# A change to a kernel

A Trainium2 kernel in raw Bass. Each change is traced through the code before it is run; then its result is given, and at the end why.

## The inputs

From the reference program:

~~~python
D_MODEL = 1024
BATCH = 1
SEQ = 512
DEPTH = 1
DEC_BATCH = 1
DEC_SEQ = 256
PAST_LEN = 128
GRID_W = 64
EPS = 1e-6
POOL_WIDTH = D_MODEL // 2
POOL_WINDOWS = (2, 4, 8, 16)
POOL_GROUPS = len(POOL_WINDOWS)
POOL_GROUP_DIM = POOL_WIDTH // POOL_GROUPS
HEAD_DIM = 64
N_Q_HEADS = 8
N_KV_HEADS = 2
GQA_GROUP = N_Q_HEADS // N_KV_HEADS
ATTN_WIDTH = N_Q_HEADS * HEAD_DIM
KV_WIDTH = N_KV_HEADS * HEAD_DIM
MIX_WIDTH = POOL_WIDTH + ATTN_WIDTH
IN_WIDTH = POOL_WIDTH + ATTN_WIDTH + 2 * KV_WIDTH
ROPE_HALF = HEAD_DIM // 2
ROPE_THETA = 10000.0
ATTN_SCALE = 1.0 / math.sqrt(HEAD_DIM)
Q_BLOCK = 128
PEER_HEADS = 8
PEER_NKEYS = 128
PEER_EXPERTS = PEER_NKEYS * PEER_NKEYS
PEER_KEY_DIM = 256
PEER_HALF = PEER_KEY_DIM // 2
PEER_TOPK = 16
PEER_CHUNK = 128
kernel_name = "hymba_pool_gqa_peer_encoder"
_drawn_inputs = setup_inputs
def setup_inputs(seed: int = 0) -> dict:
    key = jax.random.key(seed)
    ks = jax.random.split(key, 15)
    f32 = jnp.float32
    nrm = lambda k, shape, s: jax.random.normal(k, shape, f32) * s
    return {
        "x_prompt": nrm(ks[0], (BATCH, SEQ, D_MODEL), 1.0),
        "x_sample": nrm(ks[1], (DEC_BATCH, DEC_SEQ, D_MODEL), 1.0),
        "norm1_g": 1.0 + nrm(ks[2], (DEPTH, D_MODEL), 0.02),
        "w_in": nrm(ks[3], (DEPTH, D_MODEL, IN_WIDTH), D_MODEL ** -0.5),
        "pool_w": nrm(ks[4], (DEPTH, POOL_GROUPS, POOL_GROUP_DIM, POOL_GROUP_DIM), POOL_GROUP_DIM ** -0.5),
        "pool_scale": 1.0 + nrm(ks[5], (DEPTH, POOL_WIDTH), 0.02),
        "q_norm_g": 1.0 + nrm(ks[6], (DEPTH, HEAD_DIM), 0.02),
        "k_norm_g": 1.0 + nrm(ks[7], (DEPTH, HEAD_DIM), 0.02),
        "w_out": nrm(ks[8], (DEPTH, MIX_WIDTH, D_MODEL), MIX_WIDTH ** -0.5),
        "norm2_g": 1.0 + nrm(ks[9], (DEPTH, D_MODEL), 0.02),
        "peer_wq": nrm(ks[10], (DEPTH, D_MODEL, PEER_HEADS * PEER_KEY_DIM), D_MODEL ** -0.5),
        "peer_subkeys": nrm(ks[11], (DEPTH, PEER_HEADS, 2, PEER_NKEYS, PEER_HALF), PEER_HALF ** -0.5),
        "peer_u": nrm(ks[12], (DEPTH, PEER_EXPERTS, D_MODEL), D_MODEL ** -0.5),
        "peer_v": nrm(ks[13], (DEPTH, PEER_EXPERTS, D_MODEL), PEER_HEADS ** -0.5),
    }
def setup_inputs(seed=0):
    import zlib
    import numpy as np
    out = dict(_drawn_inputs(seed))
    spreads = {}
    factors = {'norm1_g': 2.779, 'pool_scale': 8.216, 'q_norm_g': 8.0, 'k_norm_g': 8.0, 'norm2_g': 21.362}
    for name, (base, spread) in spreads.items():
        noise = np.random.default_rng([zlib.crc32(name.encode()), seed]).standard_normal(out[name].shape)
        drawn = base * np.exp(spread * noise) if base else spread * noise
        out[name] = __import__('jax').numpy.asarray(drawn.astype(out[name].dtype))
    for name, factor in factors.items():
        out[name] = (out[name] * factor).astype(out[name].dtype)
    return out
~~~

## The kernel

This version passes the check below. Parts that the changes do not touch are left out, as marked.

~~~python
import numpy as np
from contextlib import ExitStack
import concourse.bass as bass
from concourse import mybir
P = 128
D = 1024
KD = D // P
SEQ_TILES = ((0, 4), (4, 2))
TT = 6
TOK = TT * P
HALF = TOK // 2
WC = 256
N_WIN, N_WOUT, HEADS = 5, 4, 8
# ... lines 14 to 17 left out
NK = 128
# ... lines 19 to 23 left out
DT = 4
NDEN, NSPA = DT * P, (TT - DT) * P
BLK = 32
NBLK = NDEN // BLK
SG = 4
NG_DEN = NDEN // SG
CH = 8
RING = 6
DOTS = 2 * NK
SBUF0 = 16512
ITEMS = 2 * DOTS
PARTS = 8 * 15
def group_slab(g):
    return 8 + g * 107 // NG_DEN
# ... lines 38 to 44 stand in the diff
    return (NK - CH + i) % NK
GELU_LATE = min(e for e in range(NK) if items_by(e) >= DOTS) + 2
class Steps:
    def __init__(self, eng, sem):
        self.eng, self.sem, self.n = eng, sem, 0
    def did(self, instruction):
        instruction.then_inc(self.sem, 1)
        self.n += 1
        return self.n
    def settle(self):
        self.eng.wait_ge(self.sem, self.n)
    def step(self, instruction):
        self.did(instruction)
        self.settle()
    def rewind(self):
        self.settle()
        self.eng.sem_inc(self.sem, -self.n)
        self.n = 0
def build(nc, io):
    F32, F32R, U32 = mybir.dt.float32, mybir.dt.float32r, mybir.dt.uint32
    ALU, ACT, AX = mybir.AluOpType, mybir.ActivationFunctionType, mybir.AxisListType
    ds = bass.ds
    ctx = ExitStack()
    with ctx:
        def sb(name, words, dt=F32):
            return ctx.enter_context(nc.sbuf_tensor(name, [P, words], dt))
        def sem(name):
            return ctx.enter_context(nc.semaphore(name))
# ... lines 73 to 79 left out
        A_ = at("arena_a", 24576, 17664)
        B_ = at("arena_b", 42240, 5760)
        KV_ = at("keys_values", 48000, 3840, F32R)
        vecs = at("vecs", 51840, 20)
        ident = at("ident", 51864, P)
        iota = at("iota", 51992, P)
        poolw = at("poolw", 52120, 4 * P)
        st = at("stats", 52632, 384)
# ... lines 88 to 97 left out
        ps = ctx.enter_context(nc.psum_tensor("ps", [P, 8, 512], F32))
        def view(buf, at, *shape):
            n = int(np.prod(shape))
            v = buf[:, at:at + n]
            if len(shape) == 2:
                return v.rearrange("p (a b) -> p a b", a=shape[0])
            if len(shape) == 3:
                return v.rearrange("p (a b c) -> p a b c", a=shape[0], b=shape[1])
            if len(shape) == 4:
                return v.rearrange("p (a b c d) -> p a b c d", a=shape[0], b=shape[1], c=shape[2])
            return v
        FTh, FTl = view(FTh_, 0, KD, TOK), view(FTl_, 0, KD, TOK)
        Wr, Wh, Wl = (view(w, 0, 2, KD, WC) for w in (Wr_, Wh_, Wl_))
        g1, g2, pool_scale = vecs[:, 0:8], vecs[:, 8:16], vecs[:, 16:20]
# ... lines 112 to 119 stand in the diff
        skT = view(A_, 15360, 16, P)
        xst = view(A_, 6144, KD, TOK)
# ... lines 122 to 127 stand in the diff
        kTh, kTl = KV_[:, 0:TOK], KV_[:, TOK:2 * TOK]
        Vh, Vl = view(KV_, 2 * TOK, TT, 192), view(KV_, 2 * TOK + TT * 192, TT, 192)
        Vh2, Vl2 = (v.rearrange("p t (a b) -> p t a b", a=3)[:, :, 0:3:2, :] for v in (Vh, Vl))
        cos = view(B_, 5376, TT, 2, 16)
        sin = view(B_, 5568, TT, 2, 16)
# ... lines 133 to 139 stand in the diff
        FDh, FDl = view(FTh_, 0, KD, NDEN), view(FTl_, 0, KD, NDEN)
        FSh, FSl = view(FTh_, KD * NDEN, KD, NSPA), view(FTl_, KD * NDEN, KD, NSPA)
        xg = view(A_, 10240, 2, D)
        g2r = B_[:, 4736:5760]
        s_early = view(A_, 0, HEADS, 2, 256)
        s_sb = view(A_, 4096, 2, 4, 256)
# ... lines 146 to 151 left out
        ur = [view(w, a, KD, P) for w, a in ((A_, 12288), (Wr_, 2048), (Wr_, 3072))]
# ... lines 153 to 155 left out
        oh_g = view(A_, 15360, 4, SG, P)
        Gst = view(A_, 0, 2, NK, BLK)
        s_in = view(A_, 9216, 2, 2, P)
        gel = view(B_, 0, 3, NDEN)
        s_cut = view(B_, 1536, 2, P)
        comb, comb_cut = B_[:, 1792:1928], B_[:, 1936:2072]
        sv = view(B_, 2080, 2, TOPK)
        sif = view(B_, 2112, 4, 2, TOPK)
        jf = view(B_, 2240, 2, 4, TOPK)
        CV = view(B_, 2368, HEADS, TOPK)
        IDX = view(B_, 2496, 2, P)
        CE = view(B_, 2752, HEADS, TOPK)
        par = view(B_, 2880, 2, 3, P)
        eq = view(B_, 3648, 4, TOPK, TOPK)
# ... lines 170 to 174 left out
        vr = view(A_, 0, 4, D)
        vh = view(vh_, 0, 4, D)
        vl = [b[:, D * i:D * i + D] for b in (vla_, vlb_) for i in range(2)]
        G2 = [view(b, a, NBLK, CH, BLK) for b, a in ((B_, 1536), (Gb_, 0))]
        gel2 = view(Wr_, 0, 4, NDEN)
        gel_kept = [gel2[:, i, :] for i in range(4)] + [gel[:, i, :] for i in (1, 2, 0)] + [poolw[:, :]]
        Aw = view(A_, 12288, 2, NDEN)
        Ah, Al = view(Wl_, 0, 2, NDEN), view(Wl_, 1024, 2, NDEN)
        yf = view(yf_, 0, DT, D)
        small_in = sem("small_in")
        xt_in = [sem(f"xt_in{i}") for i in range(KD)]
        vec_in, xr_in, sk_in = sem("vec_in"), sem("xr_in"), sem("sk_in")
        x_in = [sem(f"x_in{t}") for t in range(TT)]
        w_in = [sem(f"w_in{i}") for i in range(2)]
        band_in = [sem(f"band_in{i}") for i in range(2)]
# ... lines 190 to 199 stand in the diff
        y_mm, y_ev = sem("y_mm"), sem("y_ev")
        sq2, var2, root2, rstd2_ok, xs_act, xs_dve, xn_tr, xn_hi, xn_lo = (
            sem(n) for n in ("sq2", "var2", "root2", "rstd2_ok", "xs_act", "xs_dve", "xn_tr", "xn_hi", "xn_lo"))
        y_out, y_in = sem("y_out"), sem("y_in")
        qp_mm, qp_ev, s_mm, s_ev = (sem(n) for n in ("qp_mm", "qp_ev", "s_mm", "s_ev"))
        s_out = [sem(f"s_out{i}") for i in range(2)]
        g2_in, xg_ok = sem("g2_in"), sem("xg_ok")
        u_in = [sem(f"u_in{i}") for i in range(3)]
        u_hi, u_lo, h_mm, gelu_ok = (sem(n) for n in ("u_hi", "u_lo", "h_mm", "gelu_ok"))
        gel_out = [sem(f"gel_out{i}") for i in range(3)]
        s_load = [sem(f"s_load{i}") for i in range(2)]
        s_read, oh2_ok, oh1_ok, ohg_ok, g_mm, g_ev = (
            sem(n) for n in ("s_read", "oh2_ok", "oh1_ok", "ohg_ok", "g_mm", "g_ev"))
        g_out = [sem(f"g_out{i}") for i in range(2)]
        ce_ok, ce_exp, gate_ok, gts_ok, par_tr, par_ev = (
            sem(n) for n in ("ce_ok", "ce_exp", "gate_ok", "gts_ok", "par_tr", "par_ev"))
        ids_ok = [sem(f"ids_ok{i}") for i in range(2)]
        row_in = [sem(f"row_in{i}") for i in range(RING)]
        item_ok, hid_gelu = sem("item_ok"), sem("hid_gelu")
        v_in = [sem(f"v_in{i}") for i in range(4)]
        gel_in = [sem(f"gel_in{i}") for i in range(4)]
        G_in = [sem(f"G_in{i}") for i in range(2)]
        a_mul, a_hi, a_lo, v_hi, v_lo, a_mm, acc_done, acc_ev, done = (
            sem(n) for n in ("a_mul", "a_hi", "a_lo", "v_hi", "v_lo", "a_mm", "acc_done", "acc_ev", "done"))
        dve_step, zero_v = sem("dve_step"), sem("zero_v")
# ... lines 225 to 228 left out
        softmax_step = {t: topk_slab(30 * i + 29) + 1 for i, t in enumerate(topk_tiles)}
# ... lines 230 to 237 left out
        x_tiles = [io["x_prompt"][0, P * t:P * t + P, :] for t in range(4)] + \
                  [io["x_sample"][0, P * t:P * t + P, :] for t in range(2)]
        out_tiles = [io["y_prompt"][0, P * t:P * t + P, :] for t in range(4)] + \
                    [io["y_sample"][0, P * t:P * t + P, :] for t in range(2)]
        smalls = [(ident[:, :], io["ident"]), (iota[:, :], io["iota"]),
# ... lines 243 to 250 stand in the diff
            nc.tensor.matmul(out, lh, rh, start=first, stop=False)
            nc.tensor.matmul(out, lh, rl, start=False, stop=False)
            return nc.tensor.matmul(out, ll, rh, start=False, stop=last)
        block = ctx.enter_context(nc.Block())
        @block.sync
        def _(sp):
            def load_xt(k):
                sp.dma_start(xst[:, k, :], io["xT"][:, k, :]).then_inc(xt_in[k], 16)
            def load_w(n, slot):
                sp.dma_start(Wr[:, slot, :, :], io["w_all"][ds(n, 1), :, :, :].squeeze(0)).then_inc(w_in[slot], 16)
            sp.dma_start(vecs[:, :], io["vecs"]).then_inc(vec_in, 16)
# ... lines 262 to 265 left out
            for t in range(TT):
                sp.dma_start(y[:, t, :], x_tiles[t]).then_inc(x_in[t], 16)
            for dst, src in smalls:
                sp.dma_start(dst, src).then_inc(small_in, 16)
            for gi in range(2):
                sp.dma_start(band[:, gi, :, :], io["band"][gi]).then_inc(band_in[gi], 16)
# ... lines 272 to 274 left out
            for gi in range(2, 4):
                sp.wait_ge(pool_mm, 2 * (gi - 1))
                sp.dma_start(band[:, gi % 2, :, :], io["band"][gi]).then_inc(band_in[gi % 2], 16)
# ... lines 278 to 325 left out
            v_first = group_slab(8 * NBLK - 9) + 6
            for e in range(NK):
                for q in parts_in(e - 1):
                    i = score_unit(q)
                    if i is not None and i + 2 < 32:
                        sp.wait_ge(s_read, i + 1)
                        load_scores(i + 2)
                if v_first <= e < v_first + 4:
# ... lines 334 to 340 stand in the diff
                        load_gates(0, piece)
                if e + 6 < NK:
                    sp.wait_ge(u_lo, e + 4)
                    load_u(e + 6)
# ... lines 345 to 376 left out
            sp.wait_ge(done, 16 * TT)
        @block.scalar
        def _(act):
            act.sem_inc(exp_ok, 3)
            act.sem_inc(z_ev, 6)
            def w_split_hi(n):
# ... lines 383 to 387 left out
                nc.scalar.activation(Wh[:, n % 2, :, :], Wr[:, n % 2, :, :], ACT.Copy).then_inc(w_hi, 1)
            w_split_hi(0)
            act.wait_ge(vec_in, 16)
            for k in range(KD):
                act.wait_ge(xt_in[k], 16)
                nc.scalar.activation(FTh[:, k, :], xst[:, k, :], ACT.Copy, scale=g1[:, k:k + 1]).then_inc(ft_hi, 1)
            w_split_hi(1)
            for t in range(TT):
# ... lines 396 to 403 left out
            def z_out(c):
                for t in range(TT):
                    if c == 3 and t == 1:
                        act.wait_ge(var10, 1)
                        nc.scalar.activation(rs10, tmp10, ACT.Sqrt).then_inc(root10, 1)
                    act.wait_ge(z_mm, 6 * c + t + 1)
                    nc.scalar.activation(z[:, t, c * WC:(c + 1) * WC], ps[:, t, 0:WC], ACT.Copy,
                                         scale=rs1[:, t:t + 1]).then_inc(z_ev, 1)
            for c in range(N_WIN):
                z_out(c)
                if c + 2 < 6:
                    w_split_hi(c + 2)
            def pooled_out(gi):
                for q, (t0, n) in enumerate(SEQ_TILES):
# ... lines 418 to 449 stand in the diff
                    act.wait_ge(pv_mm, j * NG + (u // 2 + 1))
                act.wait_ge(p_tr, j * NU + (u + 5))
                nc.scalar.activation(PTh[:, u // 2 % 2, 0:n, (u % 2) * P:(u % 2 + 1) * P],
                                     ps[:, 3 + u % 3, 0:n * P].rearrange("p (a b) -> p a b", a=n),
# ... lines 454 to 477 stand in the diff
                pair(j)
            for u in range(NU - 3, NU):
                pt_out(3, u)
            o_out(3, 0)
# ... lines 482 to 484 left out
            nc.scalar.activation(table_word, rs10[:, 0:1], ACT.Sqrt)
            for t in range(TT):
# ... lines 487 to 495 left out
            for t in (4, 0, 2):
                nc.scalar.activation(xs[:, t, :], yt(t), ACT.Copy, scale=rs2[:, t:t + 1]).then_inc(xs_act, 1)
            for i in range(16):
                k = i % 8
                act.wait_ge(xn_tr, i + 1)
                nc.scalar.activation(FSh[:, k, :] if i < 8 else FDh[:, k, :],
                                     ps[:, 4 + i % 4, 0:NSPA if i < 8 else NDEN], ACT.Copy,
                                     scale=g2[:, k:k + 1]).then_inc(xn_hi, 1)
            w_split_hi(10)
            def q_out(h, n):
                act.wait_ge(qp_mm, 4 * h + n + 1)
                dst = qpT[:, h % 2, n % 2, :]
                nc.scalar.activation(dst[:, NDEN:TOK] if n < 2 else dst[:, 0:NDEN],
                                     ps[:, n, 0:NSPA if n < 2 else NDEN], ACT.Copy).then_inc(qp_ev, 1)
            def score_out(h, i):
# ... lines 511 to 514 left out
                dst = s_sb[:, h % 2, spilled[t], :] if t in spilled else s_early[:, h, t // 4, :]
                nc.scalar.activation(dst, ps[:, b, 0:256], ACT.Copy).then_inc(s_ev, 1)
            def u_split_hi(e):
                act.wait_ge(u_in[e % 3], 16 * (e // 3 + 1))
                nc.scalar.activation(uh[e % 3], ur[e % 3], ACT.Copy).then_inc(u_hi, 1)
            for h in range(HEADS):
# ... lines 521 to 536 left out
                if h + 11 < N_W:
                    act.wait_ge(w_in[(h + 11) % 2], 16 * ((h + 11) // 2 + 1))
                    act.wait_ge(qp_mm, 4 * h + 4)
                    nc.scalar.activation(Wh[:, (h + 11) % 2, :, :], Wr[:, (h + 11) % 2, :, :],
                                         ACT.Copy).then_inc(w_hi, 1)
# ... lines 542 to 545 left out
            def gated_one_hots(g):
# ... lines 547 to 555 left out
                for n in range(SG):
                    ins = nc.scalar.activation(oh_g[:, g % 4, n, :], oh_g[:, g % 4, n, :], ACT.Relu, scale=-4.0,
# ... lines 558 to 566 left out
            def exp_of(t):
                act.wait_ge(ce_ok, softmax_tiles.index(t) + 1)
                e = gts[:, t - DT, :, :] if t >= DT else CE
                nc.scalar.activation(e, e, ACT.Exp).then_inc(ce_exp, 1)
            def v_split_hi(e):
                act.wait_ge(v_in[e % 4], 16 * (e // 4 + 1))
                nc.scalar.activation(vh[:, e % 4, :], vr[:, e % 4, :], ACT.Copy).then_inc(v_hi, 1)
            def a_split_hi(e):
                act.wait_ge(a_mul, e + 1)
                nc.scalar.activation(Ah[:, e % 2, :], Aw[:, e % 2, :], ACT.Copy).then_inc(a_hi, 1)
# ... lines 577 to 625 left out
                    gelu_hid(0)
                if e == GELU_LATE:
                    gelu_hid(1)
        @block.gpsimd
        def _(pool):
# ... lines 631 to 655 stand in the diff
                    pool.wait_ge(sum_inv, j * NU + (u + 1))
                    nc.gpsimd.tensor_tensor(Pb[:, u % 4, 0:n * P], Pb[:, u % 4, 0:n * P],
                                            rrec[:, u:u + 1].to_broadcast([P, n * P]), ALU.mult).then_inc(p_ok, 1)
            with pool.Fori(0, 4) as j:
                scale(j)
            pool.wait_ge(xn_tr, 8)
            pool.wait_ge(g2_in, 16)
            for s in range(2):
                nc.gpsimd.tensor_tensor(xg[:, s, :], xg[:, s, :], g2r, ALU.mult).then_inc(xg_ok, 1)
# ... lines 665 to 688 left out
        def _(dve):
            dve.sem_inc(o_lo, 2)
            dve.sem_inc(pt_lo, 3)
            dve.sem_inc(y_ev, 6)
            tt, ts = nc.vector.tensor_tensor, nc.vector.tensor_scalar
            steps = Steps(dve, dve_step)
            def w_split_lo(n):
                dve.wait_ge(w_hi, n + 1)
                tt(Wl[:, n % 2, :, :], Wr[:, n % 2, :, :], Wh[:, n % 2, :, :].bitcast(F32),
                   ALU.subtract).then_inc(w_lo, 1)
            def newton(r, root, a, tmp, ok):
                dve.wait_ge(root, 1)
                steps.step(nc.vector.reciprocal(r, r))
                steps.step(tt(tmp[1], r, r, ALU.mult))
                steps.step(tt(tmp[1], tmp[1], a, ALU.mult))
                steps.step(ts(tmp[1], tmp[1], -0.5, 1.5, ALU.mult, ALU.add))
                return tt(r, r, tmp[1], ALU.mult)
            w_split_lo(0)
            for k in range(KD):
                dve.wait_ge(ft_hi, k + 1)
                nc.vector.scalar_tensor_tensor(FTl[:, k, :], xst[:, k, :], g1[:, k:k + 1],
                                               FTh[:, k, :].bitcast(F32), ALU.mult, ALU.subtract).then_inc(ft_lo, 1)
            w_split_lo(1)
            dve.wait_ge(sq1, TT)
            ts(tmp6, ss1, 1.0 / D, EPS, ALU.mult, ALU.add).then_inc(var1, 1)
# ... lines 714 to 716 left out
            dve.wait_ge(small_in, 16 * len(smalls))
            for t in range(TT):
                dve.wait_ge(z_ev, 6 + 12 + t + 1)
                steps.step(tt(zn[:, 0, :], z[:, t, 0:QK], z[:, t, 0:QK], ALU.mult))
                steps.step(nc.vector.tensor_reduce(ss10[:, 10 * t:10 * t + 10],
                                                   zn[:, 0, :].rearrange("p (h d) -> p h d", d=64), AX.X, ALU.add))
            ts(tmp10, ss10, 1.0 / 64, EPS, ALU.mult, ALU.add).then_inc(var10, 1)
            w_split_lo(4)
            steps.step(newton(rs10, root10, tmp10, (None, ss10), None))
# ... lines 726 to 754 stand in the diff
                nc.vector.tensor_reduce(nmax[:, u:u + 1], ps[:, u % 3, 0:n * P], AX.X, ALU.max,
                                        negate=True).then_inc(max_ok, 1)
            def pt_rest(j, u):
                n = SEQ_TILES[units[u][0]][1]
                g, cols = u // 2 % 2, slice((u % 2) * P, (u % 2 + 1) * P)
                dve.wait_ge(pt_hi, j * NU + (u + 1))
                tt(PTl[:, g, 0:n, cols], ps[:, 3 + u % 3, 0:n * P].rearrange("p (a b) -> p a b", a=n),
                   PTh[:, g, 0:n, cols].bitcast(F32), ALU.subtract).then_inc(pt_lo, 1)
            def o_rest(j, q):
                t0, n = SEQ_TILES[q]
                dve.wait_ge(o_hi, j * 2 + (q + 1))
# ... lines 766 to 784 stand in the diff
                pair(j)
            for u in range(NU - 3, NU):
                pt_rest(3, u)
            o_rest(3, 0)
            o_rest(3, 1)
            w_split_lo(6)
            dve.wait_ge(xr_in, 16 * TT)
            for c in range(N_WOUT):
                for t in range(TT):
                    dve.wait_ge(y_mm, 6 * c + t + 1)
                    cols = slice(c * WC, (c + 1) * WC)
                    tt(yt(t)[:, cols], yt(t)[:, cols], ps[:, t, 0:WC], ALU.add).then_inc(y_ev, 1)
                if c < 3:
                    w_split_lo(7 + c)
            dve.wait_ge(sq2, TT)
            ts(tmp6, ss2, 1.0 / D, EPS, ALU.mult, ALU.add).then_inc(var2, 1)
            newton(rs2, root2, tmp6, (None, ss2), None).then_inc(rstd2_ok, 1)
            for t in (5, 1, 3):
                dve.wait_ge(rstd2_ok, 1)
                ts(xs[:, t, :], yt(t), rs2[:, t:t + 1], None, ALU.mult).then_inc(xs_dve, 1)
            for i in range(16):
                k, n = i % 8, NSPA if i < 8 else NDEN
                hi, lo = (FSh, FSl) if i < 8 else (FDh, FDl)
                dve.wait_ge(xn_hi, i + 1)
                nc.vector.scalar_tensor_tensor(lo[:, k, :], ps[:, 4 + i % 4, 0:n], g2[:, k:k + 1],
                                               hi[:, k, :].bitcast(F32), ALU.mult, ALU.subtract).then_inc(xn_lo, 1)
            w_split_lo(10)
            def topk_0(s, si):
                for p in range(2):
                    steps.did(nc.vector.max(sv[:, p, 0:8], s[:, p, :]))
# ... lines 815 to 856 left out
            def keys_of(t, p, quad):
                cols = slice(64 * quad, 64 * quad + 64)
                return IDX[:, p, cols] if t < DT else idxs[:, t - DT, p, cols]
            def expert_ids(t, quad):
                s, cols = t - DT, slice(64 * quad, 64 * quad + 64)
# ... lines 862 to 897 left out
            def softmax_first(t):
                src, e = (cvs[:, t - DT, :, :], gts[:, t - DT, :, :]) if t >= DT else (CV, CE)
# ... lines 900 to 924 left out
            def part(q):
                quad, r = q // 15, q % 15
                t, h = topk_tiles[quad // 2], quad % 2 * 4 + min(r // 3, 3)
                si, ci = si_u[1][:, h % 4, :, :], ci_u[1][:, 16 * (h % 4):16 * (h % 4) + 16]
                if r == 12:
                    decode_0(1)
                elif r > 12:
                    if quad % 2 == 0 and 1 <= t < DT and r == 13:
                        dve.wait_ge(par_tr, t)
                    decode(r - 13, keys_of(t, r - 13, quad % 2))
                    if r == 14 and t >= DT:
                        expert_ids(t, quad % 2)
                elif r % 3 == 0:
                    i = score_unit(q)
                    dve.wait_ge(s_load[i % 2], 16 * (i // 2 + 1))
                    topk_0(s_in[:, i % 2, :, :], si)
                    dve.sem_inc(s_read, 1)
                elif r % 3 == 1:
                    topk_1(si, best(t, h))
                else:
                    topk_2(ci, best(t, h))
# ... lines 946 to 966 left out
            def weigh(e):
# ... lines 968 to 971 left out
                src = gel_kept[e] if e < CH else gel2[:, e % 4, :]
# ... lines 973 to 1035 left out
            for i in range(2 * DT):
                t, cols = i // 2, slice((i % 2) * 512, (i % 2 + 1) * 512)
                dve.wait_ge(acc_done, i + 1)
                tt(yf[:, t, cols], yf[:, t, cols], ps[:, (i + 4) % 8, :], ALU.add).then_inc(acc_ev, 1)
        @block.tensor
        def _(pe):
            mm = nc.tensor.matmul
            pe.sem_inc(p_tr, 4)
            pe.sem_inc(pv_mm, 2)
            pe.wait_ge(w_lo, 1)
            for k in range(KD):
                pe.wait_ge(ft_lo, k + 1)
                for t in range(TT):
                    last = pe_split_product(ps[:, t, 0:WC], FTh[:, k, t * P:(t + 1) * P], FTl[:, k, t * P:(t + 1) * P],
                                            Wh[:, 0, k, :], Wl[:, 0, k, :], k == 0, k == KD - 1)
                    if k == KD - 1:
                        last.then_inc(z_mm, 1)
            with pe.Fori(1, N_WIN) as c:
                pe.wait_ge(w_lo, c + 1)
                for t in range(TT):
                    pe.wait_ge(z_ev, c * 6 + (t + 1))
                    for k in range(KD):
                        last = pe_split_product(
                            ps[:, t, 0:WC], FTh[:, k, t * P:(t + 1) * P], FTl[:, k, t * P:(t + 1) * P],
                            Wh[:, ds(c % 2, 1), k, :].squeeze(1), Wl[:, ds(c % 2, 1), k, :].squeeze(1),
                            k == 0, k == KD - 1)
# ... lines 1062 to 1067 stand in the diff
                    for t in range(n):
# ... lines 1069 to 1075 stand in the diff
            def group_map(gi):
                for q, (t0, n) in enumerate(SEQ_TILES):
# ... lines 1078 to 1120 stand in the diff
                pe.wait_ge(p_ok, j * NU + (u + 1))
                pe.wait_ge(pt_lo, j * NU + (u + 1))
                for s in range(n):
                    last = nc.tensor.transpose(ps[:, 3 + u % 3, s * P:(s + 1) * P],
                                               Pb[:, u % 4, s * P:(s + 1) * P], ident[:, :])
                last.then_inc(p_tr, 1)
            def values(j, g):
                q, hh, t = units[2 * g]
                t0, n = SEQ_TILES[q]
                pe.wait_ge(pt_lo, j * NU + (2 * g + 5))
                pe.wait_ge(o_lo, j * 2 + (q + 1))
                feats = slice(64 * hh, 64 * hh + P)
                for s in range(n):
                    last = pe_split_product(ps[:, 6 + q, t * P:(t + 2) * P], Vh[:, t0 + s, feats],
                                            Vl[:, t0 + s, feats], PTh[:, g % 2, s, :], PTl[:, g % 2, s, :],
# ... lines 1136 to 1147 stand in the diff
                        flip(j - 1, NU - 1)
                    if u in (1, 3) and not first:
                        values(j - 1, NG - 2 + u // 2)
# ... lines 1151 to 1157 stand in the diff
            values(3, NG - 1)
            pe.wait_ge(o_lo, 2 + 8)
            with pe.Fori(0, N_WOUT) as c:
                pe.wait_ge(w_lo, c + 6)
                for t in range(TT):
                    pe.wait_ge(y_ev, c * 6 + (t + 1))
                    for k in range(KD):
                        last = pe_split_product(
                            ps[:, t, 0:WC], FTh[:, k, t * P:(t + 1) * P], FTl[:, k, t * P:(t + 1) * P],
                            Wh[:, ds((c + 1) % 2, 1), k, :].squeeze(1), Wl[:, ds((c + 1) % 2, 1), k, :].squeeze(1),
                            k == 0, k == KD - 1)
                    last.then_inc(y_mm, 1)
            pe.wait_ge(y_ev, 6 + 24)
            for i in range(16):
# ... lines 1172 to 1177 left out
                for m, t in enumerate((4, 5) if i < 8 else (0, 1, 2, 3)):
                    last = nc.tensor.transpose(ps[:, 4 + i % 4, m * P:(m + 1) * P], xs[:, t, k * P:(k + 1) * P],
                                               ident[:, :])
                last.then_inc(xn_tr, 1)
            pe.wait_ge(sk_in, 16)
            def key_scores(h, i):
# ... lines 1184 to 1186 left out
                for p in range(2):
                    last = mm(ps[:, 4 + n % 4, p * P:(p + 1) * P], qpT[:, h % 2, p, t * P:(t + 1) * P],
                              skT[:, 2 * h + p, :], start=True, stop=True)
                last.then_inc(s_mm, 1)
            for h in range(HEADS):
                ws = (9 + h) % 2
                pe.wait_ge(w_lo, h + 10)
                for n in range(4):
# ... lines 1195 to 1199 left out
                    for k in range(KD):
                        last = pe_split_product(ps[:, n, 0:NSPA if n < 2 else NDEN],
                                                Wh[:, ws, k, p * P:(p + 1) * P], Wl[:, ws, k, p * P:(p + 1) * P],
                                                fh[:, k, :], fl[:, k, :], k == 0, k == KD - 1)
                    last.then_inc(qp_mm, 1)
# ... lines 1205 to 1215 left out
            def gate_table(g):
# ... lines 1217 to 1220 left out
                for n in range(SG):
                    last = mm(ps[:, 4 + g % 2, n * P:(n + 1) * P], oh_2[:, g % 4, n, :], oh_g[:, g % 4, n, :],
# ... lines 1223 to 1233 left out
            for e in range(NK):
# ... lines 1235 to 1237 left out
                for k in range(KD):
                    last = pe_split_product(ps[:, e % 4, :], uh[e % 3][:, k, :], ul[e % 3][:, k, :],
# ... lines 1240 to 1251 left out
            for e in range(NK):
                pe.wait_ge(a_lo, e + 1)
                pe.wait_ge(v_lo, e + 1)
                for i in range(2 * DT):
                    t, cols = i // 2, slice((i % 2) * 512, (i % 2 + 1) * 512)
                    if e == 0 and i == 4:
                        pe.wait_ge(gelu_ok, NK)
                    last = pe_split_product(ps[:, (i + 4) % 8, :], Ah[:, e % 2, t * P:(t + 1) * P],
# ... lines 1260 to 1265 left out
def tables():
# ... lines 1267 to 1273 left out
    for g, w in enumerate(WINDOWS):
        m = np.zeros((n, n), f)
        for t in range(n):
            lo, hi = max(t - w // 2, 0), min(t + w - w // 2, n)
# ... lines 1278 to 1284 left out
def kernel(**inputs):
# ... lines 1286 to 1296 left out
    data = dict(
        x_prompt=a["x_prompt"], x_sample=a["x_sample"],
        xT=x.T.reshape(KD, P, TOK).transpose(1, 0, 2),
        vecs=np.concatenate([a["norm1_g"][0].reshape(8, P).T, a["norm2_g"][0].reshape(8, P).T,
                             a["pool_scale"][0].reshape(4, P).T], 1),
        gqk=np.concatenate([np.tile(a["q_norm_g"][0], 8), np.tile(a["k_norm_g"][0], 2)]),
# ... lines 1303 to 1313 left out
    io = {k: nc.dram_tensor("in_" + k, v.shape, f32, kind="ExternalInput").ap() for k, v in data.items()}
    scratch = dict(s_dram=(HEADS, P, 4, 256), g_dram=(NK // CH, P, NBLK, CH * BLK), gel_dram=(NK, P, NDEN), y_dram=(DT, P, D))
    io.update({k: nc.dram_tensor(k, s, f32, kind="Internal").ap() for k, s in scratch.items()})
    outs = dict(y_prompt=(1, 512, D), y_sample=(1, 256, D))
    io.update({k: nc.dram_tensor(k, s, f32, kind="ExternalOutput").ap() for k, s in outs.items()})
# ... lines 1319 to 1321 left out
~~~

## The check

Each version is built for the chip and then run in the instruction-level simulator with its race detector on. The run must end, and the outputs must be finite and agree with the reference within bounds. A version can fail by a data race, a semaphore race, a deadlock, NaN or inf, wrong values, a read of memory that it has not written, or a refusal by the build. The simulator fills memory that was never written with NaN and refuses most reads of bytes that still belong to an earlier tile.

## Change 1, to the kernel above

~~~diff
--- before.py
+++ after.py
@@ -38,7 +38,7 @@
 def topk_slab(q):
     return q * 82 // PARTS
 def dots_by(e):
-    return 8 * min(e + 1, 82) // 5 + 13 * max(e - 81, 0) // 5
+    return 5 * max(min(e - 3, 78), 0) // 3 + 13 * max(e - 81, 0) // 5
 def items_by(e):
     return min(ITEMS, dots_by(NK - 1) + (ITEMS - dots_by(NK - 1)) * (e + 1) // 126)
 def slab_at(i):
@@ -112,8 +112,6 @@
         y = view(A_, 0, TT, D)
         z = view(A_, 6144, TT, ZW)
         qkr = view(A_, 13824, TT, QK)
-        qT_all = view(A_, 0, 4, TOK)
-        qTh, qTl = FTh[:, 3, :], FTl[:, 3, :]
         PTh, PTl = (view(w, 0, 2, 4, 2 * P) for w in (Wh_, Wl_))
         qpT = view(A_, 6144, 2, 2, TOK)
         xs = view(A_, 6144, TT, D)
@@ -122,6 +120,7 @@
         pooled = view(B_, 0, 2, TOK)
         zn = view(B_, 1536, 2, QK)
         rt = view(B_, 2816, 2, 320)
+        rt_dve = view(A_, 0, 2, 320)
         gqk = B_[:, 3456:4096]
         band = view(B_, 4096, 2, 5, P)
         Pb = view(B_, 0, 4, 512)
@@ -133,7 +132,7 @@
         ss1, rs1, ss2, rs2, tmp6 = (st[:, 6 * i:6 * i + 6] for i in range(5))
         ss10, rs10, tmp10 = st[:, 32:92], st[:, 92:152], st[:, 152:212]
         nmax, rsum, rrec = st[:, 212:224], st[:, 224:236], st[:, 236:248]
-        table_word = st[:, 264:265]
+        table_word, exp_word = st[:, 264:265], st[:, 265:266]
         ssum8, srec8 = st[:, 248:256], st[:, 256:264]
         def yt(t):
             return y[:, t, :] if t < DT else SP_[:, (t - DT) * D:(t - DT + 1) * D]
@@ -190,10 +189,11 @@
         ft_hi, ft_lo, w_hi, w_lo = (sem(n) for n in ("ft_hi", "ft_lo", "w_hi", "w_lo"))
         sq1, var1, root1, rstd1_ok = (sem(n) for n in ("sq1", "var1", "root1", "rstd1_ok"))
         z_mm, z_ev = sem("z_mm"), sem("z_ev")
-        var10, root10, zn_ok, rope_ok, rope_step = (sem(n) for n in ("var10", "root10", "zn_ok", "rope_ok", "rope_step"))
+        var10, root10, zn_ok, rope_ok, rope_dve, rope_step = (
+            sem(n) for n in ("var10", "root10", "zn_ok", "rope_ok", "rope_dve", "rope_step"))
         pool_mm, pool_ev, mix_mm, mix_hi, mix_lo = (sem(n) for n in ("pool_mm", "pool_ev", "mix_mm", "mix_hi", "mix_lo"))
-        qk_tr, k_hi, k_lo, q_ev, q_hi, q_lo, v_parts = (
-            sem(n) for n in ("qk_tr", "k_hi", "k_lo", "q_ev", "q_hi", "q_lo", "v_parts"))
+        qk_tr, k_hi, k_lo, q_hi, q_lo, v_parts = (
+            sem(n) for n in ("qk_tr", "k_hi", "k_lo", "q_hi", "q_lo", "v_parts"))
         qk_mm, max_ok, exp_ok, sum_inv, p_ok, p_tr, pt_hi, pt_lo, pv_mm, o_hi, o_lo = (
             sem(n) for n in ("qk_mm", "max_ok", "exp_ok", "sum_inv", "p_ok", "p_tr", "pt_hi", "pt_lo", "pv_mm", "o_hi",
                              "o_lo"))
@@ -243,8 +243,18 @@
                   (poolw[:, :], io["pool_w"]), (gqk, io["gqk"].partition_broadcast(P)),
                   (B_[:, 5376:5760], io["rope"])]
         s_dram, gel_dram, g_dram, y_dram = io["s_dram"], io["gel_dram"], io["g_dram"], io["y_dram"]
-        units = [(q, hh, t + i) for q, (t0, n) in enumerate(SEQ_TILES) for t in range(0, n, 2)
-                 for hh in range(2) for i in range(2)]
+        groups = [(0, 0, 0), (1, 0, 0), (0, 0, 1), (0, 2, 0), (0, 2, 1), (1, 0, 1)]
+        units = [(q, hh, t + i) for q, t, hh in groups for i in range(2)]
+        last_group = [max(g for g, x in enumerate(groups) if x[0] == q) for q in range(2)]
+        def rope_views(t, scratch):
+            src = zn[:, t % 2, :].rearrange("p (g a i) -> p g a i", a=2, i=16)
+            dst = qkr[:, t, :].rearrange("p (g a i) -> p g a i", a=2, i=16)
+            c = cos[:, t, :, :].unsqueeze(1).to_broadcast([P, 10, 2, 16])
+            s = sin[:, t, :, :].unsqueeze(1).to_broadcast([P, 10, 2, 16])
+            ta, tb = (scratch[:, i, :].rearrange("p (h g i) -> p h g i", g=2, i=16) for i in range(2))
+            lo, hi = (src[:, :, a, :].rearrange("p (h g) i -> p h g i", g=2) for a in range(2))
+            dlo, dhi = (dst[:, :, a, :].rearrange("p (h g) i -> p h g i", g=2) for a in range(2))
+            return ta, tb, ((lo, c, hi, s, ALU.subtract, dlo), (lo, s, hi, c, ALU.add, dhi))
         NG = len(units) // 2
         NU = len(units)
         def pe_split_product(out, lh, ll, rh, rl, first, last):
@@ -334,7 +344,7 @@
                     if e == v_first:
                         sp.wait_ge(g_out[0], 16 * 4 * (NBLK // 2))
                     load_v(e - v_first)
-                if e == v_first + 9:
+                if e == v_first + 7:
                     sp.wait_ge(g_out[1], 16 * 4 * (NBLK // 2))
                     sp.wait_ge(gts_ok, 2)
                     for piece in range(4):
@@ -418,32 +428,33 @@
                     act.wait_ge(pool_mm, 2 * gi + q + 1)
                     if gi >= 2:
                         act.wait_ge(mix_mm, 2 * (gi - 2) + q + 1)
-                    nc.scalar.activation(pooled[:, gi % 2, t0 * P:(t0 + n) * P], ps[:, q, 0:n * P],
+                    nc.scalar.activation(pooled[:, gi % 2, t0 * P:(t0 + n) * P], ps[:, q + (6 if gi == 3 else 0), 0:n * P],
                                          ACT.Copy).then_inc(pool_ev, 1)
             def mix_out(gi):
                 for q, (t0, n) in enumerate(SEQ_TILES):
                     act.wait_ge(mix_mm, 2 * gi + q + 1)
-                    nc.scalar.activation(FTh[:, 4 + gi, t0 * P:(t0 + n) * P], ps[:, 2 + q, 0:n * P], ACT.Copy,
-                                         scale=pool_scale[:, gi:gi + 1]).then_inc(mix_hi, 1)
-            pooled_out(0)
-            for gi in range(1, 4):
-                pooled_out(gi)
-                mix_out(gi - 1)
+                    nc.scalar.activation(FTh[:, 4 + gi, t0 * P:(t0 + n) * P], ps[:, q + (6 if gi == 3 else 2), 0:n * P],
+                                         ACT.Copy, scale=pool_scale[:, gi:gi + 1]).then_inc(mix_hi, 1)
+            def flip_out(r):
+                act.wait_ge(qk_tr, r + 1)
+                dst, b, ok = (kTh, 6, k_hi) if r == 0 else (FTh[:, r - 1, :], 6 - 2 * (r % 2), q_hi)
+                nc.scalar.activation(dst[:, 0:512], ps[:, b, :], ACT.Copy).then_inc(ok, 1)
+                nc.scalar.activation(dst[:, 512:768], ps[:, b + 1, 0:256], ACT.Copy).then_inc(ok, 1)
+            nc.scalar.activation(exp_word, vecs[:, 0:1], ACT.Exp)
             act.wait_ge(zero_v, 2)
             nc.scalar.activation(Vh2, z[:, :, V_COL:V_COL + P].rearrange("p t (a b) -> p t a b", a=2),
                                  ACT.Copy).then_inc(v_parts, 1)
-            def take_pair(j):
-                nc.scalar.activation(qTh, qT_all[:, ds(j, 1), :].squeeze(1), ACT.Copy).then_inc(q_hi, 1)
-            for r in range(5):
-                if r == 1:
-                    mix_out(3)
-                act.wait_ge(qk_tr, r + 1)
-                dst, b, ok = (kTh, 4, k_hi) if r == 0 else (qT_all[:, r - 1, :], 4 + 2 * (r % 2), q_ev)
-                nc.scalar.activation(dst[:, 0:512], ps[:, b, :], ACT.Copy).then_inc(ok, 1)
-                nc.scalar.activation(dst[:, 512:768], ps[:, b + 1, 0:256], ACT.Copy).then_inc(ok, 1)
-                if r == 1:
-                    act.wait_ge(q_ev, 2)
-                    take_pair(0)
+            flip_out(0)
+            pooled_out(0)
+            flip_out(1)
+            pooled_out(1)
+            mix_out(0)
+            flip_out(2)
+            pooled_out(2)
+            mix_out(1)
+            flip_out(3)
+            mix_out(2)
+            flip_out(4)
             def pt_out(j, u):
                 n = SEQ_TILES[units[u][0]][1]
                 if u % 2 == 0:
@@ -454,24 +465,25 @@
                                      ACT.Copy).then_inc(pt_hi, 1)
             def o_out(j, q):
                 t0, n = SEQ_TILES[q]
-                act.wait_ge(pv_mm, j * NG + (2 * q + 6))
+                act.wait_ge(pv_mm, j * NG + (last_group[q] + 3))
                 nc.scalar.activation(FTh[:, ds(j, 1), t0 * P:(t0 + n) * P].squeeze(1), ps[:, 6 + q, 0:n * P],
                                      ACT.Copy).then_inc(o_hi, 1)
             def pair(j, first=False):
-                if not first:
-                    act.wait_ge(qk_mm, j * NU)
-                    take_pair(j)
                 for u, (q, hh, t) in enumerate(units):
                     n = SEQ_TILES[q][1]
                     act.wait_ge(max_ok, j * NU + (u + 1))
                     act.wait_ge(p_tr, j * NU + (u + 1))
                     nc.scalar.activation(Pb[:, u % 4, 0:n * P], ps[:, u % 3, 0:n * P], ACT.Exp,
                                          bias=nmax[:, u:u + 1], accum_out=rsum[:, u:u + 1]).then_inc(exp_ok, 1)
+                    if first and u == 1:
+                        pooled_out(3)
+                    if first and u == 2:
+                        mix_out(3)
                     if u >= 3:
                         pt_out(j, u - 3)
                     elif not first:
                         pt_out(j - 1, NU + u - 3)
-                    if u in (0, 5) and not first:
+                    if u in (2, 5) and not first:
                         o_out(j - 1, u // 5)
             pair(0, True)
             with act.Fori(1, 4) as j:
@@ -631,25 +643,17 @@
             for v in (Vh, Vl):
                 nc.gpsimd.memset(v.bitcast(F32), 0.0).then_inc(zero_v, 1)
             steps = Steps(pool, rope_step)
-            for t in range(TT):
-                pool.wait_ge(zn_ok, t + 1)
-                src = zn[:, t % 2, :].rearrange("p (g a i) -> p g a i", a=2, i=16)
-                dst = qkr[:, t, :].rearrange("p (g a i) -> p g a i", a=2, i=16)
-                ta = rt[:, 0, :].rearrange("p (h g i) -> p h g i", g=2, i=16)
-                tb = rt[:, 1, :].rearrange("p (h g i) -> p h g i", g=2, i=16)
-                c = cos[:, t, :, :].unsqueeze(1).to_broadcast([P, 10, 2, 16])
-                s = sin[:, t, :, :].unsqueeze(1).to_broadcast([P, 10, 2, 16])
-                def part(v, a):
-                    return v[:, :, a, :].rearrange("p (h g) i -> p h g i", g=2)
-                for first, second, op, o in ((c, s, ALU.subtract, 0), (s, c, ALU.add, 1)):
-                    steps.did(nc.gpsimd.tensor_tensor(ta, part(src, 0), first, ALU.mult))
-                    steps.step(nc.gpsimd.tensor_tensor(tb, part(src, 1), second, ALU.mult))
-                    ins = nc.gpsimd.tensor_tensor(part(dst, o), ta, tb, op)
-                    if o == 0:
+            for t in range(0, TT, 2):
+                pool.wait_ge(zn_ok, t // 2 + 1)
+                ta, tb, turns = rope_views(t, rt)
+                for a, c, b, s, op, dst in turns:
+                    steps.did(nc.gpsimd.tensor_tensor(ta, a, c, ALU.mult))
+                    steps.step(nc.gpsimd.tensor_tensor(tb, b, s, ALU.mult))
+                    ins = nc.gpsimd.tensor_tensor(dst, ta, tb, op)
+                    if op == ALU.subtract:
                         steps.step(ins)
-                    else:
-                        ins.then_inc(rope_ok, 1)
-                        pool.wait_ge(rope_ok, t + 1)
+                ins.then_inc(rope_ok, 1)
+                pool.wait_ge(rope_ok, t // 2 + 1)
             def scale(j):
                 for u, (q, hh, t) in enumerate(units):
                     n = SEQ_TILES[q][1]
@@ -726,29 +730,49 @@
             rq = rs10.rearrange("p (t h) -> p t h", h=10)
             steps.step(ts(rq[:, :, 0:8], rq[:, :, 0:8], 0.125, None, ALU.mult))
             for t in range(TT):
-                if t >= 2:
-                    dve.wait_ge(rope_ok, t - 1)
+                if t >= 2 and t % 2 == 0:
+                    dve.wait_ge(rope_ok, t // 2)
                 steps.step(tt(zn[:, t % 2, :].rearrange("p (h d) -> p h d", d=64),
                               z[:, t, 0:QK].rearrange("p (h d) -> p h d", d=64),
                               rs10[:, 10 * t:10 * t + 10].unsqueeze(2).to_broadcast([P, 10, 64]), ALU.mult))
-                tt(zn[:, t % 2, :], zn[:, t % 2, :], gqk, ALU.mult).then_inc(zn_ok, 1)
+                ins = tt(zn[:, t % 2, :], zn[:, t % 2, :], gqk, ALU.mult)
+                if t % 2 == 0:
+                    ins.then_inc(zn_ok, 1)
+                    continue
+                steps.step(ins)
+                ta, tb, turns = rope_views(t, rt_dve)
+                for a, c, b, s, op, dst in turns:
+                    steps.did(tt(ta, a, c, ALU.mult))
+                    steps.step(tt(tb, b, s, ALU.mult))
+                    steps.step(tt(dst, ta, tb, op))
+                dve.sem_inc(rope_dve, 1)
             w_split_lo(5)
             def mix_rest(gi):
                 for q, (t0, n) in enumerate(SEQ_TILES):
                     dve.wait_ge(mix_hi, 2 * gi + q + 1)
                     nc.vector.scalar_tensor_tensor(
-                        FTl[:, 4 + gi, t0 * P:(t0 + n) * P], ps[:, 2 + q, 0:n * P], pool_scale[:, gi:gi + 1],
+                        FTl[:, 4 + gi, t0 * P:(t0 + n) * P], ps[:, q + (6 if gi == 3 else 2), 0:n * P],
+                        pool_scale[:, gi:gi + 1],
                         FTh[:, 4 + gi, t0 * P:(t0 + n) * P].bitcast(F32), ALU.mult, ALU.subtract).then_inc(mix_lo, 1)
-            for gi in range(3):
-                mix_rest(gi)
+            def q_rest(r):
+                for i, (b, c) in enumerate(((0, 512), (1, 256))):
+                    dve.wait_ge(q_hi, 2 * (r - 1) + i + 1)
+                    tt(FTl[:, r - 1, b * 512:b * 512 + c], ps[:, 6 - 2 * (r % 2) + b, 0:c],
+                       FTh[:, r - 1, b * 512:b * 512 + c].bitcast(F32), ALU.subtract).then_inc(q_lo, 1)
             dve.wait_ge(v_parts, 1)
             tt(Vl2, z[:, :, V_COL:V_COL + P].rearrange("p t (a b) -> p t a b", a=2), Vh2.bitcast(F32),
                ALU.subtract).then_inc(v_parts, 1)
             for b, c in ((0, 512), (1, 256)):
                 dve.wait_ge(k_hi, b + 1)
-                tt(kTl[:, b * 512:b * 512 + c], ps[:, 4 + b, 0:c], kTh[:, b * 512:b * 512 + c].bitcast(F32),
+                tt(kTl[:, b * 512:b * 512 + c], ps[:, 6 + b, 0:c], kTh[:, b * 512:b * 512 + c].bitcast(F32),
                    ALU.subtract).then_inc(k_lo, 1)
-            mix_rest(3)
+            q_rest(1)
+            mix_rest(0)
+            q_rest(2)
+            mix_rest(1)
+            q_rest(3)
+            mix_rest(2)
+            q_rest(4)
             def row_max(j, u):
                 n = SEQ_TILES[units[u][0]][1]
                 dve.wait_ge(qk_mm, j * NU + (u + 1))
@@ -766,19 +790,19 @@
                 tt(FTl[:, ds(j, 1), t0 * P:(t0 + n) * P].squeeze(1), ps[:, 6 + q, 0:n * P],
                    FTh[:, ds(j, 1), t0 * P:(t0 + n) * P].squeeze(1).bitcast(F32), ALU.subtract).then_inc(o_lo, 1)
             def pair(j, first=False):
-                dve.wait_ge(q_hi, j + 1)
-                tt(qTl, qT_all[:, ds(j, 1), :].squeeze(1), qTh.bitcast(F32), ALU.subtract).then_inc(q_lo, 1)
                 row_max(j, 0)
                 for u in range(NU):
                     if u + 1 < NU:
                         row_max(j, u + 1)
                     dve.wait_ge(exp_ok, j * NU + (u + 4))
                     nc.vector.reciprocal(rrec[:, u:u + 1], rsum[:, u:u + 1]).then_inc(sum_inv, 1)
+                    if first and u == 2:
+                        mix_rest(3)
                     if u >= 3:
                         pt_rest(j, u - 3)
                     elif not first:
                         pt_rest(j - 1, NU + u - 3)
-                    if u in (0, 5) and not first:
+                    if u in (2, 5) and not first:
                         o_rest(j - 1, u // 5)
             pair(0, True)
             with dve.Fori(1, 4) as j:
@@ -1062,6 +1086,8 @@
                     last.then_inc(z_mm, 1)
             def windows(gi):
                 pe.wait_ge(band_in[gi % 2], 16 * (gi // 2 + 1))
+                if gi == 3:
+                    pe.wait_ge(q_lo, 8)
                 for q, (t0, n) in enumerate(SEQ_TILES):
                     if gi:
                         pe.wait_ge(pool_ev, 2 * (gi - 1) + q + 1)
@@ -1069,7 +1095,7 @@
                         srcs = [(s, 3 if s < t else 4 if s > t else 0 if t == 0 else 2 if t == n - 1 else 1)
                                 for s in range(max(t - 1, 0), min(t + 2, n))]
                         for m, (s, kind) in enumerate(srcs):
-                            last = mm(ps[:, q, t * P:(t + 1) * P],
+                            last = mm(ps[:, q + (6 if gi == 3 else 0), t * P:(t + 1) * P],
                                       z[:, t0 + s, POOL_COL + gi * P:POOL_COL + (gi + 1) * P],
                                       band[:, gi % 2, kind, :], start=m == 0, stop=m == len(srcs) - 1)
                     last.then_inc(pool_mm, 1)
@@ -1078,43 +1104,42 @@
                     pe.wait_ge(pool_ev, 2 * gi + q + 1)
                     if gi:
                         pe.wait_ge(mix_lo, 2 * (gi - 1) + q + 1)
-                    mm(ps[:, 2 + q, 0:n * P], poolw[:, gi * P:(gi + 1) * P],
+                    mm(ps[:, q + (6 if gi == 3 else 2), 0:n * P], poolw[:, gi * P:(gi + 1) * P],
                        pooled[:, gi % 2, t0 * P:(t0 + n) * P], start=True, stop=True).then_inc(mix_mm, 1)
-            pe.wait_ge(z_ev, 6 + 30)
-            pe.wait_ge(small_in, 16 * len(smalls))
-            windows(0)
             def flip_qk(r):
-                pe.wait_ge(rope_ok, TT)
                 if r == 2:
                     pe.wait_ge(k_lo, 2)
                 elif r >= 3:
-                    pe.wait_ge(q_ev, 2 * (r - 2))
+                    pe.wait_ge(q_lo, 2 * (r - 2))
                 col = K_COL if r == 0 else (r - 1) * P
                 for t in range(TT):
-                    last = nc.tensor.transpose(ps[:, 4 + 2 * (r % 2) + t // 4, (t % 4) * P:(t % 4 + 1) * P],
+                    last = nc.tensor.transpose(ps[:, 6 - 2 * (r % 2) + t // 4, (t % 4) * P:(t % 4 + 1) * P],
                                                qkr[:, t, col:col + P], ident[:, :])
                 last.then_inc(qk_tr, 1)
+            pe.wait_ge(small_in, 16 * len(smalls))
+            pe.wait_ge(rope_ok, TT // 2)
+            pe.wait_ge(rope_dve, TT // 2)
+            flip_qk(0)
+            pe.wait_ge(z_ev, 6 + 30)
+            windows(0)
+            flip_qk(1)
             windows(1)
             group_map(0)
+            flip_qk(2)
             windows(2)
             group_map(1)
-            windows(3)
+            flip_qk(3)
             group_map(2)
-            flip_qk(0)
-            group_map(3)
-            for r in range(1, 5):
-                flip_qk(r)
+            flip_qk(4)
             pe.wait_ge(k_lo, 2)
-            pe.wait_ge(q_ev, 8)
-            pe.wait_ge(v_parts, 2)
-            pe.wait_ge(mix_lo, 8)
+            pe.wait_ge(q_lo, 2)
             def scores(j, u):
                 q, hh, t = units[u]
                 t0, n = SEQ_TILES[q]
                 rows, cols = slice(64 * hh, 64 * hh + 64), slice((t0 + t) * P, (t0 + t + 1) * P)
                 keys = slice(t0 * P, (t0 + n) * P)
                 pe.wait_ge(exp_ok, j * NU + (u + 1))
-                pe_split_product(ps[:, u % 3, 0:n * P], qTh[rows, cols], qTl[rows, cols], kTh[rows, keys],
+                pe_split_product(ps[:, u % 3, 0:n * P], FTh[rows, j, cols], FTl[rows, j, cols], kTh[rows, keys],
                                  kTl[rows, keys], True, True).then_inc(qk_mm, 1)
             def flip(j, u):
                 n = SEQ_TILES[units[u][0]][1]
@@ -1136,12 +1161,20 @@
                                             hh == s == 0, hh == 1 and s == n - 1)
                 last.then_inc(pv_mm, 1)
             def pair(j, first=False):
-                pe.wait_ge(q_lo, j + 1)
                 for u in range(3):
+                    if first and u == 2:
+                        pe.wait_ge(mix_lo, 6)
                     scores(j, u)
+                if first:
+                    windows(3)
                 for u in range(NU):
                     if u + 3 < NU:
                         scores(j, u + 3)
+                    if first and u == 0:
+                        group_map(3)
+                    if first and u == 5:
+                        pe.wait_ge(mix_lo, 8)
+                        pe.wait_ge(v_parts, 2)
                     if u >= 1:
                         flip(j, u - 1)
                     elif not first:
@@ -1151,7 +1184,7 @@
                     if u >= 5 and u % 2 == 1:
                         values(j, u // 2 - 2)
             pair(0, True)
-            with pe.Fori(1, 4) as j:
+            for j in range(1, 4):
                 pair(j)
             flip(3, NU - 1)
             values(3, NG - 2)
~~~

### Trace

1. The hunks, in order.
- `dots_by`: a new ramp for the dot items.
- Views: `qT_all`, `qTh`, `qTl` go; `rt_dve` appears at A_ 0..639; `exp_word` appears at `st` word 265.
- Semaphores: `rope_dve` is added and `q_ev` removed.
- `units` now comes from `groups`; `last_group` and `rope_views` are new.
- SP: the gate load moves to `v_first + 7`.
- ACT: pooled and mixed group 3 use banks 6/7; `flip_out` writes q straight into FTh[:, r-1]; `pooled_out(3)` and `mix_out(3)` move inside `pair(0, True)`; `o_out` for q=0 moves to u=2.
- Pool ropes even tiles and DVE odd tiles.
- DVE: `q_rest` is added, and `mix_rest(3)` moves into the pair.
- PE: flips interleave with windows, `windows(3)` and `group_map(3)` sit inside the first pair, and the pair loop is unrolled.

2. Rope. Pool takes t=0,2,4 and `zn_ok` reaches 3. Pool waits `t // 2 + 1`, which is 1, 2, 3. DVE rewrites zn slot 0 at t=2 after `rope_ok` 1 and at t=4 after 2. Slot 1 belongs to DVE alone, and `steps.step` settles between uses. `rt_dve` overlays y tile 0, whose squares are counted by `dve.wait_ge(sq1, TT)` beforehand. `rope_views` gives [P,10,2,16] on both engines, all in SBUF, which is legal. `rope_dve` reaches 3, as does PE's `TT // 2`. The second load of y is in lines left out, so its gate cannot be read.

3. Flip banks. r=0,2,4 use banks 6/7 and r=1,3 use banks 4/5. flip 0 may run while z still drains banks 0 to 5, and its banks are disjoint from those. flip 1 follows `pe.wait_ge(z_ev, 6 + 30)`. flip 2 waits `k_lo` 2; flip 3 waits `q_lo` 2 (r=1); flip 4 waits `q_lo` 4 (r=2). Each is the DVE reader of the pair being reused. `windows(3)` waits `q_lo` 8 before writing banks 6/7. Closed.

4. Does q in FTh[:, 0..3] collide with the x features there? The z matmuls precede flip 1 on PE, and the skill page on TensorE says matmuls complete in program order, so `qk_tr` 2 comes after them. `o_out(j, q)` overwrites row j after `pv_mm`, behind every `scores(j, *)`. Closed.

5. New unit order. `last_group` is [4, 5]. `o_out(j, 0)` waits 6j+7; with the preset of 2 that is five groups, 0 to 4. q=1 waits 6j+8, which is six groups. In pair j, PE issues `values(j-1, 4)` at u=1 and `values(j-1, 5)` at u=3; ACT waits for them at u=2 and u=5. `values(j, 0)` at u=5 needs `o_lo` 2j+1, supplied by `o_rest(j-1, 0)` at DVE u=2. `values(j, 1)` at u=7 needs 2j+2, supplied at u=5. Bank 6 runs hh 0, 1 for t=0 and only then for t=2, so the second clearing start finds the first sum finished. Bank 7 gets groups 1 and 5 only. Closed.

6. Could the first pair deadlock? PE: scores 0, 1, 2, then `windows(3)`, needing `pool_ev` 5 and 6 from `pooled_out(2)`, already done on ACT. Then scores 3 needs `exp_ok` 4, which is exp(0). `group_map(3)` needs `pool_ev` 7 and 8, issued by ACT after exp(1), which needs only scores 1. `mix_out(3)` follows exp(2), needing only scores 2. DVE's `mix_rest(3)` follows row_max(3) and `exp_ok` 6. PE's `mix_lo` 8 at u=5 is then met. No cycle.

7. PSUM in that pair. `scores(0, 2)` enters bank 2 after `mix_lo` 6, which clears mixed banks 2/3. Scores 0 and 1 enter banks 0/1 after `group_map(2)` waited `pool_ev` 5 and 6. `values(0, 0)` enters bank 6 after `mix_lo` 8. Closed.

8. SBUF in that pair. Group 3's pooled tile is now written and read while softmax tiles are live. Where do they lie? `pooled = view(B_, 0, 2, TOK)` with TOK = 768: slot 1 is B_ words 768..1535. `Pb = view(B_, 0, 4, 512)`: slot 0 is 0..511, slot 1 is 512..1023, slot 2 is 1024..1535, slot 3 starts at 1536. gi=3 takes `pooled[:, 1, ...]`, so q=0 writes 768..1279 and q=1 writes 1280..1535.

9. The overlap against the first trips. Units 0 and 1 are (0,0,0) and (0,0,1), n=4, so exp(1) writes Pb[1] words 512..1023. Straight after it, `if first and u == 1: pooled_out(3)` writes words 768..1279 on the same queue. Words 768..1023 of Pb[1] are thus replaced by pooled values while Pb[1] still has two users: Pool's in-place `tensor_tensor(Pb[:, u % 4, 0:n * P], ...)` for u=1, and PE's `flip(0, 1)`.

10. Does anything order Pool's scale of u=1 against that write? Pool waits `sum_inv` 2, which DVE raises after `exp_ok` 5, i.e. exp(1). `pooled_out(3)` waits `pool_mm` 7 and 8 and `mix_mm` 3 and 4. Neither chain holds the other: `pool_mm` comes from `windows(3)`, which waits `q_lo`, `band_in` and `pool_ev`, never `p_ok`; Pool waits neither `pool_ev` nor `mix_mm`. So two engines touch words 768..1023, both writing, with no order between them.

11. The other side of the overlap. exp(2) is unit (1,0,0), n=2, and writes Pb[2] words 1024..1279. It waits `max_ok` 3 and `p_tr` 3, the latter already met by the preset 4. `group_map(3)` reads pooled slot 1 words 768..1279 on PE after `pool_ev` 7. No wait on `mix_mm` stands before exp(2); `mix_out(3)` with that wait comes after it. So ACT overwrites PE's moving operand without an order: a second race.

12. Did an earlier layout keep them apart? The removed sequence ran `pooled_out(3)` and `group_map(3)` before PE's `mix_lo` 8 wait and the first scores, so Pb was written only after pooled was dead. The move removes that separation. Neither view is changed in the diff.

13. Remaining places. The `exp_word` activation reads `vecs` after `vec_in` and is a scratch write. PE's unrolled `j` indexes FTh with plain integers. `dots_by` tops out at 130 + 119 = 249, below DOTS 256, and `items_by(127)` still reaches 512. The consumers of the item counts and the second-phase gate loads are partly left out.

14. Weighing. The pool against Pb overlap is met in the first attention pair, at units 1 and 2, on every schedule, because no semaphore path joins the accesses. It would also spoil values, but the race detector meets the unordered accesses first. No deadlock was found ahead of it. The forecast is a data race in SBUF on B_ words 768..1279.

Verdict before the run: it fails with a data race (chance of passing: 4 in 100).

### Result

The version failed with a data race.

~~~text
RaceCondition: Single-core race (core 0)
WRITE(arena_b_55) without proper synchronization with prior op WRITE(arena_b_55) which is Pool instruction #27, but this WRITE is only synchronized with Pool instructions through #25.
Prior Instruction I-5102 :  PL TensorTensor wait:S[sum_inv]>=R[Pool_tmp_5099] out=[dt.float32@arena_b_55_set+512:[[5760, 128], [1, 512]]] in=[dt.float32@arena_b_55_set+512:[[5760, 128], [1, 512]], dt.float32@stats_61_set+237:[[384, 128], [0, 512]]] op=AluOpType.mult  update:S[p_ok]++1
Current Instruction I-1238 : ACT Activation wait:S[mix_mm]>=3 out=[dt.float32@arena_b_55_set+768:[[5760, 128], [1, 512]]] in=[dt.float32@ps_set+3072:[[4096, 128], [1, 512]], 0, 1, 0] func=ActivationFunctionType.Copy  update:S[pool_ev]++1
~~~

## Trying a fix

Steps 9 and 10 found it: the message's Pool write at `arena_b` +512 is `scale` on `Pb[:, 1, ...]`, and the ACT write at +768 is `pooled_out(3)` from bank 6 (`ps` +3072). Moving `pooled` past `Pb`'s 2048 words also cures step 11's race.

~~~diff
--- before.py
+++ after.py
@@ -118,5 +118,5 @@
         skT = view(A_, 15360, 16, P)
         xst = view(A_, 6144, KD, TOK)
-        pooled = view(B_, 0, 2, TOK)
+        pooled = view(B_, 2048, 2, TOK)
         zn = view(B_, 1536, 2, QK)
         rt = view(B_, 2816, 2, 320)
~~~

`pooled` now covers B_ words 2048..3583, clear of `Pb` (0..2047) and `band` (from 4096). It overlays parts of `zn`, `rt` and `gqk`, but PE waits `rope_ok` 3 and `rope_dve` 3 before `windows(0)`, and each `pooled_out` waits `pool_mm`, so those are dead. The remaining risk is a second fault this race hid, likely in left-out consumers of `dots_by` or of the earlier gate load; a pass is favoured. Chance of passing: 82 in 100.

The patched version passed the check.

The run confirms that the patched version passes; it was not run on a chip. The patch cures the fault: the new range shares no word with `Pb`, and no wait was added. The printed lines show nothing given up, since `pooled_out(3)` and `group_map(3)` stay inside the first pair. No run tested the change's other hunks alone.

## Why change 1 failed

The deciding rule is that two engines' accesses to shared words, at least one of them a write, need a semaphore path between them; the message shows two writes without one. In the kernel before the change, `pe.wait_ge(mix_lo, 8)` stood between `group_map(3)` and the first scores, so `Pb` was written only after `pooled` was dead.

A chip would likely be harmed (not run): `flip(0, 1)` follows `group_map(3)` on PE, which waits for `pool_ev` 7 and 8, so it could read pooled values as probabilities.

The trace in hindsight. The forecast was right, and its cause is the real one. Steps 8 to 10 decided it.

Step 11 is false in "No wait on `mix_mm` stands before exp(2)": `pooled_out(3)` precedes exp(2) and waits `mix_mm` 3 and 4. What is absent is a wait for 7, the `group_map(3)` q=0 product. The second race it names, exp(2) on words 1024..1279 against that matmul's read, therefore stands by the code, though no message showed it. The patched version lacks it, since `pooled` no longer shares words with `Pb`.

The pass of the patched version supports what the trace says of rope, flips and the unit order only for the simulator. Steps 2 and 13 said which parts rest on lines left out.

To carry over. When a change moves a stage so that it overlaps a later one, list every buffer of both stages as word ranges in the shared arena, and for each overlapping pair that the old order used to separate, find a semaphore path or give the two buffers separate words.
